# A change to a kernel

A Trainium2 kernel in raw Bass. Each change is traced through the code before it is run; then its result is given, and at the end why.

## The inputs

From the reference program:

~~~python
D_MODEL = 1024
BATCH = 1
SEQ = 512
DEPTH = 1
CHUNK = 64
RET_HEADS = 4
RET_QK_DIM = 256
RET_V_DIM = 256
RET_QK = RET_HEADS * RET_QK_DIM
RET_V = RET_HEADS * RET_V_DIM
POOL_WINDOWS = (2, 4, 8, 16)
POOL_GROUPS = 4
POOL_GROUP_DIM = 256
POOL_WIDTH = POOL_GROUPS * POOL_GROUP_DIM
N_BRANCH = 2
IN_WIDTH = 2 * RET_QK + 2 * RET_V + POOL_WIDTH + N_BRANCH * D_MODEL
D_FF = 2816
ROPE_BASE = 10000.0
NORM_EPS = 1e-6
FFN_RES_WEIGHT = 0.5
D_MIX = D_MODEL
D_CONV = D_MIX // 2
CONV_GROUPS = 8
CONV_GROUP_DIM = D_CONV // CONV_GROUPS
CONV_WIDTH = 3
GDN_HEADS = 4
GDN_HEAD_DIM = (D_MIX - D_CONV) // GDN_HEADS
GDN_WIDTH = GDN_HEADS * GDN_HEAD_DIM
GDN_CONV_WIDTH = 4
GDN_CHUNK = 64
D_IN_PROJ = 3 * D_CONV + 4 * GDN_WIDTH + 2 * GDN_HEADS
_drawn_inputs = setup_inputs
def setup_inputs(seed=0):
    out = dict(first_inputs(seed))
    for name, value in second_inputs(seed + 1).items():
        if name != "x":
            out[name + "_2"] = value
    return out
def setup_inputs(seed=0):
    import zlib
    import numpy as np
    out = dict(_drawn_inputs(seed))
    spreads = {}
    factors = {'norm_ffn1': 3.792,
     'norm_mix': 2.679,
     'gate_bias': 8.0,
     'pool_scale': 4.948,
     'norm_ffn2': 5.662,
     'gdn_dt_bias_2': 64.0,
     'gdn_out_norm_2': 3.844,
     'ffn2_norm_2': 3.477,
     'gdn_A_log_2': 8.0}
    for name, (base, spread) in spreads.items():
        noise = np.random.default_rng([zlib.crc32(name.encode()), seed]).standard_normal(out[name].shape)
        drawn = base * np.exp(spread * noise) if base else spread * noise
        out[name] = __import__('jax').numpy.asarray(drawn.astype(out[name].dtype))
    for name, factor in factors.items():
        out[name] = (out[name] * factor).astype(out[name].dtype)
    return out
~~~

## The kernel

This version passes the check below. Parts that the changes do not touch are left out, as marked.

~~~python
from contextlib import ExitStack
import numpy as np
import concourse.bass as bass
from concourse import mybir
F32 = mybir.dt.float32
F32R = mybir.dt.float32r
ALU = mybir.AluOpType
ACT = mybir.ActivationFunctionType
P = 128
S = 512
D = 1024
KD = D // P
# ... lines 13 to 21 left out
SLOTS = 4
LIMIT = 211968
LEAD = 2
TILES = 8
# ... lines 26 to 93 left out
BANKED = ("ab", "turnab", "cum", "turnk", "turnv", "rows", "kk", "qk", "turnl", "turna", "turnx", "first", "second",
# ... lines 95 to 99 left out
RING = {job: int(bank) for job, bank in zip([job for job in PE_ORDER if job[0] in BANKED and job not in
                                             [("ab", (part,)) for part in range(1, 4)]], BANKS)}
VEC = {}
NV = 0
# ... lines 104 to 115 left out
LANES = NT // 2
# ... lines 117 to 128 left out
def build(nc, weights, x_t, vectors, const0, const1, const2, out):
    with ExitStack() as ctx:
        top = [0]
        def sbuf_at(name, offset, shape, dt=F32):
            with ExitStack() as c:
                if offset:
                    c.enter_context(nc.sbuf_tensor(name + "_below", [P, offset // 4], F32))
                t = c.enter_context(nc.sbuf_tensor(name, [P] + list(shape), dt))
            size = 4 * int(np.prod(shape))
            top[0] = max(top[0], offset + size)
            return t, offset + (size + 31) // 32 * 32
        def sem(name):
            return ctx.enter_context(nc.semaphore(name))
        at = 0
        h, at = sbuf_at("h", at, [KD, S])
        x_hi, at = sbuf_at("x_hi", at, [KD, S], F32R)
        x_lo, at = sbuf_at("x_lo", at, [KD, S], F32R)
        w_raw, _ = sbuf_at("w_raw", at, [SLOTS, TILES * P])
        w_lo, at = sbuf_at("w_lo", at, [SLOTS, TILES * P], F32R)
        w_hi, at = sbuf_at("w_hi", at, [SLOTS, TILES * P], F32R)
        square_r, _ = sbuf_at("square_r", at, [2, S], F32R)
        square, at = sbuf_at("square", at, [2, S])
        sumsq, at = sbuf_at("sumsq", at, [S])
        root, at = sbuf_at("root", at, [8])
        inv, at = sbuf_at("inv", at, [8])
        rstd, at = sbuf_at("rstd", at, [S])
        vec, at = sbuf_at("vec", at, [NV])
        cst, at = sbuf_at("cst", at, [NC0])
        rtok, at = sbuf_at("rtok", at, [8])
        w_ab, at = sbuf_at("w_ab", at, [KD, 16], F32R)
        ones_r, at = sbuf_at("ones_r", at, [P], F32R)
        arena = (at + 2047) // 2048 * 2048
        hid_hi, a = sbuf_at("hid_hi", arena, [KF, S], F32R)
        hid_lo, a = sbuf_at("hid_lo", a, [KF, S], F32R)
        f_gate, a = sbuf_at("f_gate", a, [2, S])
        f_sig, a = sbuf_at("f_sig", a, [2, S])
        f_mul, a = sbuf_at("f_mul", a, [2, S])
        f_hid, a = sbuf_at("f_hid", a, [2, S])
        sumsq2, b = sbuf_at("sumsq2", a, [S])
        r_one, b = sbuf_at("r_one", b, [S])
        square2_r, _ = sbuf_at("square2_r", b, [2, S], F32R)
        square2, b = sbuf_at("square2", b, [2, S])
        assert b <= LIMIT
        pooled_hi, half = sbuf_at("pooled_hi", arena, [KD, S], F32R)
        pooled_lo, b = sbuf_at("pooled_lo", half, [KD, S], F32R)
        merged1, half = sbuf_at("merged1", arena, [KD, S])
        qk, a = sbuf_at("qk", half, [4, S])
        r_raw, a = sbuf_at("r_raw", a, [2, S])
        silu_g, a = sbuf_at("silu_g", a, [2, S])
        assert a == b
        merged_hi, a = sbuf_at("merged_hi", half, [KD, S], F32R)
        merged_lo, b = sbuf_at("merged_lo", a, [KD, S], F32R)
        v_tok, a = sbuf_at("v_tok", a, [NT, D])
        mix_hi, a = sbuf_at("mix_hi", a, [KD, S], F32R)
        mix_lo, a = sbuf_at("mix_lo", a, [KD, S], F32R)
        p_raw, b = sbuf_at("p_raw", a, [2, PADP + S])
        p_sum, b = sbuf_at("p_sum", b, [2, PADP + S])
        p_out, pool_end = sbuf_at("p_out", b, [2, S])
# ... lines 187 to 191 left out
        final_hi, _ = sbuf_at("final_hi", arena, [4, S], F32R)
        pair_lt, _ = sbuf_at("pair_lt", arena + 2 * 4 * S, [LANES, S])
        pair_y, _ = sbuf_at("pair_y", arena + 4 * 4 * S, [LANES, S])
        pair_v, _ = sbuf_at("pair_v", arena + 6 * 4 * S, [LANES, S])
# ... lines 196 to 198 left out
        pair_x, _ = sbuf_at("pair_x", a, [LANES, S])
        pair_p, _ = sbuf_at("pair_p", a + 2 * 4 * S, [LANES, S])
        z_t, a = sbuf_at("z_t", a, [HEADS, S])
        lower_x, a = sbuf_at("lower_x", a, [HEADS, S])
        gdn_hi, _ = sbuf_at("gdn_hi", a, [HEADS, S], F32R)
        y_inv_t, a = sbuf_at("y_inv_t", a, [HEADS, S])
        gdn_lo, _ = sbuf_at("gdn_lo", a, [HEADS, S], F32R)
# ... lines 206 to 223 left out
        mixb = [ctx.enter_context(nc.psum_tensor(f"mixb{i}", [P, S], F32)) for i in range(3)]
# ... lines 225 to 266 left out
        summed = sem("summed")
        rooted = sem("rooted")
        inverted = sem("inverted")
        normed = sem("normed")
        spread = sem("spread")
        c_normed = sem("c_normed")
        f_sig_done = sem("f_sig_done")
        f_step = sem("f_step")
        f_mul_done = sem("f_mul_done")
        hid_hi_done = sem("hid_hi_done")
        hid_done = sem("hid_done")
        chained = sem("chained")
        sq2_done = sem("sq2_done")
        sq2_summed = sem("sq2_summed")
        h_chain = sem("h_chain")
# ... lines 282 to 286 left out
        pool_out_done = sem("pool_out_done")
        pooled_hi_done = sem("pooled_hi_done")
        pooled_done = sem("pooled_done")
        m_sig_done = sem("m_sig_done")
        mix_hi_done = sem("mix_hi_done")
        mix_done = sem("mix_done")
        rotated = sem("rotated")
        g_ready = sem("g_ready")
        scores_done = sem("scores_done")
        weighted = sem("weighted")
        av_done = sem("av_done")
        ret_copied = sem("ret_copied")
        ret_normed = sem("ret_normed")
        tok_turned = sem("tok_turned")
# ... lines 301 to 406 left out
        NORM = [("norm_ffn1", None, None), ("norm_mix", "ffn0_out", 0.5), ("norm_ffn2", "mix_out", 1.0),
# ... lines 408 to 412 left out
        def _(sp):
# ... lines 414 to 427 left out
            for t in range(2):
                half = slice(t * S // 2, (t + 1) * S // 2)
                for i, m in enumerate(LAST_ORDER):
# ... lines 431 to 434 left out
                    sp.dma_start(out[:, m, half], h[:, m, half]).then_inc(stored, 16)
            sp.wait_ge(stored, 2 * 16 * KD)
        @block.tensor
        def _(pe):
            def product(slot, j, bank, hi, lo, start, stop):
                w = slice(j * P, (j + 1) * P)
# ... lines 441 to 448 left out
            def dense(n, a, hi, lo, middle=None, tiles=None, at=3, later=None):
                take_block(n)
                take_bank(a)
                for k in range(KD):
                    if tiles:
                        pe.wait_ge(tiles, k + 1)
                    last = product(n % SLOTS, k, acc[a % 4][:, :], hi[:, k, :], lo[:, k, :], k == 0, k == KD - 1)
                    if k == at and middle:
                        middle()
                    if k == 4 and later:
                        later()
                last.then_inc(block_done, 1)
            def norm_sum(name, sources, wait, value):
                pe.wait_ge(wait, value)
                if SUM[name]:
                    pe.wait_ge(rooted, SUM[name])
                if name == "ret0":
# ... lines 466 to 469 left out
            def split_sum(name, pair=None):
                pair = square_r if pair is None else pair
# ... lines 472 to 478 left out
                pe.matmul(sums[:, :], ones_r[:, :], pair[:, 1, :], start=True, stop=False)
                pe.matmul(sums[:, :], ones_r[:, :], pair[:, 0, :], start=False, stop=True).then_inc(summed, 1)
            def token_turn(name):
                pe.wait_ge(normed, WIDE[name] + 1)
                for t in range(NT):
                    last = pe.transpose(sums[:, t:t + 1], rstd[0:1, t * P:(t + 1) * P], ident[0:1, 0:1])
                last.then_inc(tok_turned, 1)
            def ffn(f):
                first, out0 = FIRST[f"ffn{f}_in"], OUT0[f"ffn{f}_in"]
                r = FFN_NORM[f]
                for k in range(KD):
# ... lines 490 to 495 left out
                    last = product(0, k, acc[0][:, :], x_hi[:, k, :], x_lo[:, k, :], k == 0, k == KD - 1)
                last.then_inc(block_done, 1)
                dense(first + 1, out0 + 1, x_hi, x_lo, middle=(lambda: split_sum(f"norm{r}")) if f else None,
                      at={1: 2, 2: 0, 3: 4}.get(f, 0))
                if f == 2:
                    split_sum("norm3b", square2_r)
                dense(first + 2, out0 + 2, x_hi, x_lo, middle=None if f else lambda: split_sum("norm0"))
                dense(first + 3, out0 + 3, x_hi, x_lo)
                with pe.Fori(1, 2 * KF // SLOTS) as i:
                    for b in range(SLOTS):
                        pe.wait_ge(lo_split, SLOTS * i + (first + b + 1))
                        pe.wait_ge(drained, SLOTS * i + (out0 + b - 3))
                        for k in range(KD):
                            last = product(b, k, acc[b][:, :], x_hi[:, k, :], x_lo[:, k, :], k == 0, k == KD - 1)
# ... lines 510 to 530 left out
            def last_sum(t):
# ... lines 532 to 537 left out
                for i in (2 * t, 2 * t + 1):
                    tokens = slice(i * P, (i + 1) * P)
# ... lines 540 to 542 left out
            def last_spread(t):
                pe.wait_ge(tail_dve, TAIL_DVE["inverse", t])
                for bank in (mixb[t], mixb[2]):
# ... lines 546 to 550 left out
            def last_tile(n, a):
                for t in range(2):
                    half = slice(t * S // 2, (t + 1) * S // 2)
                    take_bank(a + t)
                    for k in range(KF):
# ... lines 556 to 559 left out
                        last = product((n + part) % SLOTS, k % TILES, acc[(a + t) % 4][:, half], hid_hi[:, k, half],
                                       hid_lo[:, k, half], k == 0, k == KF - 1)
# ... lines 562 to 583 left out
            def take(job, semaphore, value):
                at = RING[job]
                if at in emptied:
                    pe.wait_ge(*emptied[at])
                elif at < 2:
                    pe.wait_ge(drained, OUT0["gdn"])
                emptied[at] = (semaphore, value)
# ... lines 591 to 783 left out
            stages = dict(d=piece, norm=norm_four, tok=token_four, ab=ab, turnab=turn_ab, cum=cum, qsum=q_sum,
                          turnk=turn_k, turnv=turn_v, rows=rows, kk=key_products, qk=query_products, turnl=turn_l,
# ... lines 786 to 790 left out
            for k in range(KD):
# ... lines 792 to 795 left out
                last = product(n % SLOTS, k, acc[a % 4][:, :], x_hi[:, k, :], x_lo[:, k, :], k == 0, k == KD - 1)
            last.then_inc(block_done, 1)
            split_sum("norm1")
            for j in range(1, 4):
                dense(n + j, a + j, x_hi, x_lo)
                if j == 2:
                    token_turn("norm1")
            def values(half):
                n, a = FIRST[("v", "v2")[half]], OUT0[("v", "v2")[half]]
                for part in range(4):
                    b = n + part
                    take_block(b)
                    for kk in range(2):
                        k = 2 * part + kk
                        w = slice(kk * S, (kk + 1) * S)
                        for t in range(NT):
                            x = slice(t * P, (t + 1) * P)
                            if k == 0:
                                take_bank(a + t)
                            pe.matmul(acc[t][:, :], x_hi[:, k, x], w_hi[:, b % SLOTS, w], start=k == 0, stop=False)
                            pe.matmul(acc[t][:, :], x_lo[:, k, x], w_hi[:, b % SLOTS, w], start=False, stop=False)
                            last = pe.matmul(acc[t][:, :], x_hi[:, k, x], w_lo[:, b % SLOTS, w], start=False,
# ... lines 818 to 822 left out
            for j in range(4):
                dense(FIRST["pool_in2"] + j, OUT0["pool_in2"] + j, x_hi, x_lo)
# ... lines 825 to 837 left out
            for hd in range(HEADS):
                b, o = n + 6 * hd, a + 6 * hd
                for j in range(2):
                    dense(b + j, o + j, x_hi, x_lo)
                if hd:
                    split_sum(f"ret{hd - 1}")
                for j in range(2, 5):
                    dense(b + j, o + j, x_hi, x_lo)
                def scores(i):
                    if i >= 2:
                        pe.wait_ge(weighted, 4 * hd + i - 1)
                    elif hd:
                        pe.wait_ge(ret_copied, 2 * hd)
                    for d in range(2):
                        last = pe.matmul(mixb[i % 2][:, 0:S - i * P], qk[:, 2 + d, i * P:(i + 1) * P],
                                         qk[:, d, i * P:S], start=d == 0, stop=d == 1)
                    last.then_inc(scores_done, 1)
                def later_scores():
                    scores(2)
                    scores(3)
                def early_scores():
                    pe.wait_ge(rotated, 4 * (hd + 1))
                    scores(0)
                    scores(1)
                dense(b + 5, o + 5, x_hi, x_lo, middle=early_scores, later=later_scores, at=0)
                for e in range(2):
                    if e == 0 and hd:
                        pe.wait_ge(ret_copied, 2 * hd - 1)
                    bank = mixb[2] if e == 0 else mixb[0]
                    col = hd * DK + e * P
                    for i in range(NT):
                        if e == 0:
# ... lines 870 to 910 left out
        def _(act):
            def split(n):
                if n < NB:
                    slot = n % SLOTS
                    act.wait_ge(loaded[slot], 16 * (n // SLOTS + 1))
                    act.activation(w_hi[:, slot, :], w_raw[:, slot, :], ACT.Copy).then_inc(hi_split, 1)
            def split_in_loop(b, turn):
                slot = b % SLOTS
                act.wait_ge(loaded[slot], 16 * turn + 16 * (b // SLOTS + 1))
                act.activation(w_hi[:, slot, :], w_raw[:, slot, :], ACT.Copy).then_inc(hi_split, 1)
            def residual(r, m):
                gain, phase, _ = NORM[r]
# ... lines 923 to 929 left out
                if gain:
                    act.activation(x_hi[:, m, :], h[:, m, :], ACT.Copy, scale=vcol(gain, m)).then_inc(x_hi_done, 1)
# ... lines 932 to 935 left out
                if r == 6:
                    act.activation(h[:, m, :], h[:, m, :], ACT.Copy, scale=vcol("final_norm_2", m)).then_inc(y_scaled, 1)
            def last_tile():
                m = KD - 1
                act.wait_ge(sq_summed, 7 * KD - 2)
                for t in range(2):
                    half = slice(t * S // 2, (t + 1) * S // 2)
                    act.wait_ge(tail_dve, TAIL_DVE["h", t])
                    act.activation(square[:, 1, half], h[:, m, half], ACT.Square).then_inc(tail_act, 1)
                    act.activation(h[:, m, half], h[:, m, half], ACT.Copy, scale=vcol("final_norm_2", m)).then_inc(y_scaled, 1)
# ... lines 946 to 949 left out
                    act.activation(rstd[:, half], mixb[2][:, 0:S // 2], ACT.Copy).then_inc(tail_act, 1)
            def round_sum(name, whole, semaphore, value, pair=None):
                pair = square_r if pair is None else pair
                act.wait_ge(semaphore, value)
                act.activation(pair[:, 1, :], whole, ACT.Copy).then_inc(sum_hi, 1)
# ... lines 955 to 961 left out
            def ffn(f):
# ... lines 963 to 967 left out
                        split_in_loop(b + LEAD, turn)
                def turn_of(i):
                    q0 = 2 * i
                    turn = i + first // SLOTS
                    for u in range(2):
                        half_pair(2 * u, i, turn, u)
                        act.wait_ge(drained, 2 * q0 + (out0 + 2 * u + 1))
                        act.activation(f_sig[:, u, :], f_gate[:, u, :], ACT.Sigmoid).then_inc(f_sig_done, 1)
                        half_pair(2 * u + 1, i, turn, u)
                        act.wait_ge(drained, 2 * q0 + (out0 + 2 * u + 2))
                        act.activation(hid_hi[:, q0 + u, :], f_hid[:, u, :], ACT.Copy).then_inc(hid_hi_done, 1)
                r = FFN_NORM[f]
                if f:
                    round_norm(r)
                if f:
# ... lines 983 to 988 left out
                take_root(f"norm{r}", 1.0 / D, r_one[:, :] if f == 2 else rstd[:, :])
                if f == 2:
                    act.wait_ge(h_chain, 1)
                    act.activation(rstd[:, :], rstd[:, :], ACT.Sqrt, scale=1.0 / D, bias=eps).then_inc(rooted, 1)
                split(first + 2 + LEAD)
                for u in range(2):
                    act.wait_ge(drained, out0 + 2 * u + 1)
                    act.activation(f_sig[:, u, :], f_gate[:, u, :], ACT.Sigmoid).then_inc(f_sig_done, 1)
                    if u:
                        split(first + 2 * u + 1 + LEAD)
                    act.wait_ge(drained, out0 + 2 * u + 2)
                    act.activation(hid_hi[:, u, :], f_hid[:, u, :], ACT.Copy).then_inc(hid_hi_done, 1)
                with act.Fori(1, 2 * KF // SLOTS) as i:
                    turn_of(i)
                first, r = FIRST[f"ffn{f}_out"], [1, 3, 4, 6][f]
# ... lines 1004 to 1010 left out
            def gated_mix(phase, sig0):
                first, out0 = FIRST[phase], OUT0[phase]
                branch = 0 if phase == "ret_up" else 1
                for j, (kind, m) in enumerate(GATED):
                    split(first + j + LEAD)
                    if kind == "gate":
# ... lines 1017 to 1020 left out
                        act.activation(m_sig[:, m % 2, :], m_tmp[:, m % 2, :], ACT.Sigmoid,
# ... lines 1022 to 1024 left out
                    elif phase == "ret_up":
                        act.wait_ge(merged_sum, m + 1)
                        act.activation(merged_hi[:, m, :], merged1[:, m, :], ACT.Copy).then_inc(merged_hi_done, 1)
            def ret_tail_root(hd):
                take_root(f"ret{hd}", 1.0 / DK, sumsq[:, :])
            def ret_tail_split(hd):
                for e in range(2):
                    act.wait_ge(ret_gated, 2 * hd + e + 1)
                    act.activation(mix_hi[:, 2 * hd + e, :], r_raw[:, e, :], ACT.Copy).then_inc(mix_hi_done, 1)
# ... lines 1034 to 1036 left out
            act.activation(w_hi[:, 0, 0:BEGIN], w_raw[:, 0, 0:BEGIN], ACT.Copy).then_inc(w_hi_begun, 1)
            act.wait_ge(tables_loaded, 16)
            for i, (begin, end) in enumerate(X_PARTS):
                act.wait_ge(x_loaded[i], 16)
                for m in range(begin, end):
                    act.activation(x_hi[:, m, :], h[:, m, :], ACT.Copy, scale=vcol("norm_ffn1", m)).then_inc(x_hi_done, 1)
                if i == 0:
                    act.wait_ge(loaded[0], 16)
                    act.activation(w_hi[:, 0, BEGIN:], w_raw[:, 0, BEGIN:], ACT.Copy).then_inc(hi_split, 1)
            split(1)
            for m in range(KD):
                if m >= 4:
                    act.wait_ge(sq_summed, m - 3)
                pair = square if m % 4 < 2 else square2
                act.activation(pair[:, m % 2, :], h[:, m, :], ACT.Square).then_inc(sq_done, 1)
# ... lines 1052 to 1054 left out
            act.activation(ones_r[:, :], ones, ACT.Copy).then_inc(ones_done, 1)
            ffn(0)
            n, a = FIRST["pool_in"], OUT0["pool_in"]
            def pooled_split(j):
                act.wait_ge(pool_out_done, j + 1)
                act.activation(pooled_hi[:, j, :], p_out[:, j % 2, :], ACT.Copy).then_inc(pooled_hi_done, 1)
            for j in range(16):
                split(n + j + LEAD)
                if j == 0:
                    round_norm(1)
                    take_root("norm1", 1.0 / D, rstd[:, :])
# ... lines 1066 to 1068 left out
            for g in range(4):
                split(n + g + LEAD)
                act.wait_ge(block_done, n + g + 1)
                for m in range(2):
                    j = 2 * g + m
                    act.activation(mix_hi[:, j, :], acc[(a + j) % 4][:, :], ACT.Copy,
# ... lines 1075 to 1077 left out
            for hd in range(HEADS):
                b, o = n + 6 * hd, a + 6 * hd
                split(b + LEAD)
                split(b + 1 + LEAD)
                if hd:
                    round_ret(hd - 1)
                    ret_tail_root(hd - 1)
                split(b + 2 + LEAD)
                split(b + 3 + LEAD)
                for e in range(2):
                    split(b + 4 + e + LEAD)
                    if hd and e == 0:
                        ret_tail_split(hd - 1)
                    act.wait_ge(drained, o + 4 + e + 1)
                    act.activation(m_sig[:, e, :], m_tmp[:, e, :], ACT.Sigmoid).then_inc(m_sig_done, 1)
                for e in range(2):
                    act.wait_ge(av_done, 2 * hd + e + 1)
                    if hd:
                        act.wait_ge(mix_done, 2 * hd - 1 + e)
                    bank = mixb[2] if e == 0 else mixb[0]
                    act.activation(r_raw[:, e, :], bank[:, :], ACT.Copy)
# ... lines 1099 to 1104 left out
            act.activation(w_ab[:, :, 0:8], vcol("w_ab", 0, 64).rearrange("p (k n) -> p k n", k=KD),
                           ACT.Copy).then_inc(wab_hi, 1)
# ... lines 1107 to 1110 left out
            ring = [acc[2], acc[3]] + mixb
# ... lines 1112 to 1117 left out
            def norm_root(i):
                take_root("norm4", 1.0 / D, rstd[:, :])
            def ab_copy(i):
                act.wait_ge(ab_done, 1)
                act.activation(c_gate[0:16, 0, :], ring[RING["ab", (0,)]][0:16, :], ACT.Copy).then_inc(ab_copied, 1)
            def ab_functions(i):
                act.wait_ge(ab_ready, 1)
                act.activation(sm("beta"), sm("beta"), ACT.Sigmoid)
                act.activation(sm("neg_a")[:, 0:4], vcol("A_log", 0, 4), ACT.Exp)
                step(act.activation(sm("u"), sm("nz"), ACT.Exp))
                act.activation(sm("w"), sm("u"), ACT.Copy, bias=1.0)
                act.activation(sm("lnw"), sm("u"), ACT.Ln, bias=one).then_inc(ab_act, 1)
            def cum_functions(i):
                bank = ring[RING["cum", (0,)]]
                act.wait_ge(ab_done, 3)
                act.activation(sm("cum"), bank[:, 0:16], ACT.Copy)
                act.activation(sm("total"), bank[:, 16:32], ACT.Copy)
# ... lines 1135 to 1139 left out
            def silu(s):
# ... lines 1141 to 1151 left out
                act.activation(out, source, ACT.Silu).then_inc(silu_done, 1)
# ... lines 1153 to 1160 left out
            def key_diagonal(c):
                act.wait_ge(k_diag, c + 1)
                for hd in range(HEADS):
                    tile = pair_of(pair_p, c % 2)[:, hd, :]
                    last = act.activation(tile, tile, ACT.Copy, accum_out=sm("nk")[:, 4 * c + hd:4 * c + hd + 1])
                last.then_inc(k_norm2, 1)
            def key_copy(hd):
                act.wait_ge(k_turned, hd + 1)
                act.activation(k_tk[:, :, hd, :], bank_of("turnk", hd)[:, 0:NT - 1, :], ACT.Copy).then_inc(k_copied, 1)
# ... lines 1170 to 1172 left out
            def scores_turned(c):
                act.wait_ge(a_turned, c + 1)
                act.activation(chunk(decay_a, c), bank_of("turna", c), ACT.Copy).then_inc(at_copied, 1)
            def new_copy(c):
                act.wait_ge(vn_done, c + 1)
                act.activation(v_tk[:, c, :, :], bank_of("vn", c), ACT.Copy).then_inc(vn_copied, 1)
            def query_scale(c):
# ... lines 1180 to 1182 left out
                for hd in range(HEADS):
                    last = act.activation(chunk(lower_x, c)[:, hd, :], bank[:, hd, :], ACT.Copy,
# ... lines 1185 to 1196 left out
            def out_hi(c):
                act.wait_ge(o_gated, c + 1)
                act.activation(chunk(gdn_hi, c), chunk(z_t, c), ACT.Copy).then_inc(o_hi, 1)
# ... lines 1200 to 1208 left out
            def conv_widen(i):
                act.wait_ge(inverted, i + 1)
                wide = square[:, i % 2, :].rearrange("p (t n) -> p t n", t=2 * NT)
                act.activation(wide, inv[:, 0:8].unsqueeze(2).to_broadcast([P, 2 * NT, 64]), ACT.Copy).then_inc(c_wide, 1)
# ... lines 1213 to 1226 left out
            def conv_hi(i):
# ... lines 1228 to 1231 left out
                act.activation(final_hi[:, i, :], c_y[:, i % 2, :], ACT.Copy).then_inc(c_hi, 1)
# ... lines 1233 to 1244 left out
            for m in range(KD):
                act.wait_ge(drained, a + m + 1)
                act.activation(x_hi[:, m, :], h[:, m, :], ACT.Copy, scale=vcol("ffn2_norm_2", m)).then_inc(x_hi_done, 1)
# ... lines 1248 to 1255 left out
        def _(dve):
            step = counter(dve, dve_step)
            def split(n):
                if n < NB:
                    slot = n % SLOTS
                    dve.wait_ge(hi_split, n + 1)
                    dve.tensor_tensor(w_lo[:, slot, :], w_raw[:, slot, :], w_hi[:, slot, :].bitcast(F32),
                                      ALU.subtract).then_inc(lo_split, 1)
            def residual(r, m):
# ... lines 1265 to 1277 left out
                if gain:
                    dve.wait_ge(x_hi_done, KD * [0, 1, 2, 3, 4, 5][r] + m + 1)
                    dve.scalar_tensor_tensor(x_lo[:, m, :], h[:, m, :], vcol(gain, m), x_hi[:, m, :].bitcast(F32),
                                             ALU.mult, ALU.subtract).then_inc(x_done, 1)
            def rest_sum(name, whole, pair=None):
                pair = square_r if pair is None else pair
                dve.wait_ge(sum_hi, SPLIT[name] + 1)
                dve.tensor_tensor(pair[:, 0, :], whole, pair[:, 1, :].bitcast(F32), ALU.subtract).then_inc(sum_lo, 1)
# ... lines 1286 to 1293 left out
            def last_tile():
                m, a = KD - 1, OUT0["ffn3_out"] + KD - 1
                def evacuate_half(t):
                    half = slice(t * S // 2, (t + 1) * S // 2)
# ... lines 1298 to 1303 left out
                def scaled(t, tiles):
                    half = slice(t * S // 2, (t + 1) * S // 2)
                    dve.wait_ge(tail_pe, TAIL_PE["spread", t])
                    for i in tiles:
                        dve.wait_ge(y_scaled, i + 1 if i < m else KD + t)
                        dve.tensor_tensor(h[:, i, half], mixb[t][:, 0:S // 2], h[:, i, half], ALU.mult).then_inc(y_ready, 1)
# ... lines 1310 to 1324 left out
            def ffn(f):
# ... lines 1326 to 1337 left out
                if f == 2:
                    dve.wait_ge(summed, SUM["norm3b"] + 1)
                    step(dve.tensor_tensor(rstd[:, :], sums[:, :], r_one[:, :], ALU.mult))
                    dve.tensor_tensor(rstd[:, :], rstd[:, :], r_one[:, :], ALU.mult).then_inc(h_chain, 1)
                    invert_root("norm3b", rstd[:, :])
                    step(dve.tensor_tensor(rstd[:, :], rstd[:, :], r_one[:, :], ALU.mult))
                for u in range(2):
                    dve.wait_ge(block_done, first + 2 * u + 1)
                    dve.tensor_tensor(f_gate[:, u, :], acc[2 * u][:, :], rstd[:, :], ALU.mult).then_inc(drained, 1)
                    split(first + u + 2 + LEAD)
                    dve.wait_ge(block_done, first + 2 * u + 2)
                    dve.wait_ge(f_mul_done, KF * f + u + 1)
                    dve.tensor_tensor(f_hid[:, u, :], acc[2 * u + 1][:, :], f_mul[:, u, :],
                                      ALU.mult).then_inc(drained, 1)
                with dve.Fori(1, 2 * KF // SLOTS) as i:
                    for u in range(2):
                        for b in (2 * u, 2 * u + 1):
                            slot = (b + LEAD) % SLOTS
                            dve.wait_ge(hi_split, SLOTS * i + (first + b + LEAD + 1))
                            dve.tensor_tensor(w_lo[:, slot, :], w_raw[:, slot, :], w_hi[:, slot, :].bitcast(F32),
                                              ALU.subtract).then_inc(lo_split, 1)
# ... lines 1359 to 1362 left out
                            else:
                                dve.wait_ge(f_mul_done, 2 * i + (KF * f + u + 1))
# ... lines 1365 to 1374 left out
            def gated_mix(phase, sig0):
                first, out0 = FIRST[phase], OUT0[phase]
                for j, (kind, m) in enumerate(GATED):
# ... lines 1378 to 1385 left out
                    if kind == "gate":
# ... lines 1387 to 1390 left out
                        dve.tensor_tensor(m_tmp[:, m % 2, :], bank, rstd[:, :], ALU.mult).then_inc(drained, 1)
# ... lines 1392 to 1398 left out
                    else:
# ... lines 1400 to 1404 left out
                        dve.tensor_tensor(merged_lo[:, m, :], merged1[:, m, :], merged_hi[:, m, :].bitcast(F32),
                                          ALU.subtract).then_inc(merged_done, 1)
# ... lines 1407 to 1411 left out
            def ret_tail_split(hd):
                for e in range(2):
                    j = 2 * hd + e
                    dve.wait_ge(mix_hi_done, KD + j + 1)
                    dve.tensor_tensor(mix_lo[:, j, :], r_raw[:, e, :], mix_hi[:, j, :].bitcast(F32),
                                      ALU.subtract).then_inc(mix_done, 1)
            dve.wait_ge(w_hi_begun, 1)
            dve.tensor_tensor(w_lo[:, 0, 0:BEGIN], w_raw[:, 0, 0:BEGIN], w_hi[:, 0, 0:BEGIN].bitcast(F32),
                              ALU.subtract).then_inc(w_lo_begun, 1)
            dve.wait_ge(tables_loaded, 16)
            for m in range(KD):
                residual(0, m)
                if m == 0:
                    dve.wait_ge(hi_split, 1)
                    dve.tensor_tensor(w_lo[:, 0, BEGIN:], w_raw[:, 0, BEGIN:], w_hi[:, 0, BEGIN:].bitcast(F32),
                                      ALU.subtract).then_inc(lo_split, 1)
            split(1)
            for m in range(KD):
                dve.wait_ge(sq_done, m + 1)
                pair = square if m % 4 < 2 else square2
                if m == 0:
                    dve.tensor_copy(sumsq[:, :], pair[:, 0, :]).then_inc(sq_summed, 1)
                else:
                    dve.wait_ge(sq_summed, m)
                    dve.tensor_tensor(sumsq[:, :], sumsq[:, :], pair[:, m % 2, :], ALU.add).then_inc(sq_summed, 1)
# ... lines 1437 to 1440 left out
            def pooled_split(j):
                dve.wait_ge(pooled_hi_done, j + 1)
                dve.tensor_tensor(pooled_lo[:, j, :], p_out[:, j % 2, :], pooled_hi[:, j, :].bitcast(F32),
                                  ALU.subtract).then_inc(pooled_done, 1)
            for b in range(16):
                half, j = b // 8, 4 * (b // 8) + b % 4
                if b != 1:
                    split(n + b + LEAD)
                if b == 0:
                    rest_norm(1)
                    split(n + 1 + LEAD)
                    invert_root("norm1", rstd[:, :])
# ... lines 1453 to 1455 left out
                if b % 8 < 4:
# ... lines 1457 to 1459 left out
                    dve.tensor_tensor(p_raw[:, j % 2, PADP:], acc[(a + b) % 4][:, :], rstd[:, :],
                                      ALU.mult).then_inc(drained, 1)
                elif b % 4 == 3:
                    for t in range(NT):
                        if t < NT - 1:
                            dve.wait_ge(v_bank, (NT - 1) * half + t + 1)
                        else:
                            dve.wait_ge(block_done, n + b + 1)
                        dve.tensor_scalar(v_tok[:, t, half * S:(half + 1) * S], acc[t][:, :], rtok[:, t:t + 1], None,
# ... lines 1469 to 1472 left out
            for g in range(4):
                split(n + g + LEAD)
                for m in range(2):
                    j = 2 * g + m
                    dve.wait_ge(mix_hi_done, j + 1)
                    dve.scalar_tensor_tensor(mix_lo[:, j, :], acc[(a + j) % 4][:, :], vcol("pool_scale", j),
                                             mix_hi[:, j, :].bitcast(F32), ALU.mult, ALU.subtract).then_inc(drained, 1)
            gated_mix("pool_up", 0)
            n, a = FIRST["heads"], OUT0["heads"]
            dve.wait_ge(k1_loaded, 16)
            cos, sin = k1c[:, C_COS:C_COS + S], k1c[:, C_SIN:C_SIN + S]
            step(dve.tensor_tensor(cos, cos, rstd[:, :], ALU.mult))
            step(dve.tensor_tensor(sin, sin, rstd[:, :], ALU.mult))
            for hd in range(HEADS):
                b, o = n + 6 * hd, a + 6 * hd
                def rotate(pair):
                    w = 2 * hd + pair
                    split(b + 2 * pair + LEAD)
                    split(b + 2 * pair + 1 + LEAD)
                    if hd and pair == 0:
                        add_ret(hd - 1)
                        rest_ret(hd - 1)
                    dve.wait_ge(block_done, b + 2 * pair + 2)
                    first, second = (acc[(o + 2 * pair + i) % 4][:, :] for i in range(2))
                    if w:
                        dve.wait_ge(rotated, 2 * w)
# ... lines 1499 to 1508 left out
                for e in range(2):
# ... lines 1510 to 1514 left out
                        dve.wait_ge(g_ready, 2 * hd - 1 + e)
                    else:
                        dve.wait_ge(m_sig_done, 8)
                    dve.tensor_tensor(m_tmp[:, e, :], acc[(o + 4 + e) % 4][:, :], rstd[:, :],
                                      ALU.mult).then_inc(drained, 1)
                    if e == 0:
                        if hd:
                            dve.wait_ge(av_done, 2 * hd)
                        for i in range(NT):
                            dve.wait_ge(scores_done, 4 * hd + i + 1)
                            off, width = scored_at(i), S - i * P
                            dve.tensor_tensor(scored[:, off:off + width], mixb[i % 2][:, 0:width],
# ... lines 1527 to 1534 left out
            dve.tensor_tensor(w_ab[:, :, 8:16], vcol("w_ab", 0, 64).rearrange("p (k n) -> p k n", k=KD),
                              w_ab[:, :, 0:8].bitcast(F32), ALU.subtract).then_inc(wab_done, 1)
# ... lines 1537 to 1539 left out
            ring = [acc[2], acc[3]] + mixb
# ... lines 1541 to 1546 left out
            def norm_inverse(i):
                invert_root("norm4", rstd[:, :])
            def norm_square(i):
                step(dve.tensor_tensor(rstd2[:, :], rstd[:, :], rstd[:, :], ALU.mult))
# ... lines 1551 to 1585 left out
            def left(i):
                dve.wait_ge(ab_act, 2)
                dve.tensor_tensor(sm("e_left"), sm("total"), sm("cum"), ALU.subtract).then_inc(ab_ready, 1)
# ... lines 1589 to 1595 left out
                dve.tensor_tensor(sm("read"), sm("beta_n2"), sm("e_cum"), ALU.mult).then_inc(k_scaled, 1)
# ... lines 1597 to 1600 left out
            def evacuate(j):
# ... lines 1602 to 1604 left out
                bank, scale = acc[j % 2][:, :], rstd[:, :]
# ... lines 1606 to 1652 left out
            def rows(c):
# ... lines 1654 to 1656 left out
                dve.tensor_tensor(e, per_head("cum", c), bank_of("rows", c), ALU.subtract).then_inc(row_used, 1)
# ... lines 1658 to 1672 left out
            def scores(c):
                dve.wait_ge(qk_done, c + 1)
                dve.wait_ge(l_raw, c + 1)
                dve.tensor_tensor(chunk(decay_a, c), bank_of("qk", c), chunk(decay_a, c), ALU.mult).then_inc(a_done, 1)
# ... lines 1677 to 1694 left out
            def next_inverse(lane, i):
                dve.wait_ge(yp_done[lane], i + 1)
                dve.wait_ge(y_step[lane], i + 1)
                dve.tensor_tensor(pair_of(pair_v, lane), pair_of(pair_v, lane), bank_of("second", lane, i),
                                  ALU.subtract).then_inc(y_step[lane], 1)
# ... lines 1700 to 1720 left out
            def read_state(c):
# ... lines 1722 to 1725 left out
                dve.tensor_tensor(v_tk[:, c, :, :], v_tk[:, c, :, :], chunk(level_mp, c), ALU.subtract).then_inc(r_done, 1)
# ... lines 1727 to 1762 left out
            def out_lo(c):
                dve.wait_ge(o_hi, c + 1)
                dve.tensor_tensor(chunk(gdn_lo, c), chunk(z_t, c), chunk(gdn_hi, c).bitcast(F32),
                                  ALU.subtract).then_inc(o_split, 1)
# ... lines 1767 to 1794 left out
            def conv_lo(i):
# ... lines 1796 to 1799 left out
                dve.tensor_tensor(final_lo[:, 3 - i, :], c_y[:, i % 2, :], final_hi[:, i, :].bitcast(F32),
                                  ALU.subtract).then_inc(c_split, 1)
# ... lines 1802 to 1810 left out
            def mixed_lo(m):
                dve.wait_ge(x_hi_done, KD * 5 + m + 1)
                dve.scalar_tensor_tensor(x_lo[:, m, :], h[:, m, :], vcol("ffn2_norm_2", m), x_hi[:, m, :].bitcast(F32),
                                         ALU.mult, ALU.subtract).then_inc(x_done, 1)
# ... lines 1815 to 1828 left out
        def _(pool):
# ... lines 1830 to 1847 left out
                                           ALU.add).then_inc(sq2_summed, 1)
            def ffn(f):
                out0 = OUT0[f"ffn{f}_in"]
                with pool.Fori(0, KF // 2) as i:
                    for u in range(2):
                        q = 2 * i + (KF * f + u)
                        pool.wait_ge(f_sig_done, q + 1)
                        pool.tensor_tensor(f_mul[:, u, :], f_gate[:, u, :], f_sig[:, u, :], ALU.mult).then_inc(f_step, 1)
                        pool.wait_ge(f_step, q + 1)
                        pool.tensor_tensor(f_mul[:, u, :], f_mul[:, u, :], rstd[:, :], ALU.mult).then_inc(f_mul_done, 1)
                        pool.wait_ge(hid_hi_done, q + 1)
                        pool.tensor_tensor(hid_lo[:, 2 * i + u, :], f_hid[:, u, :], hid_hi[:, 2 * i + u, :].bitcast(F32),
                                           ALU.subtract).then_inc(hid_done, 1)
                if f == 2:
                    for m in range(KD):
                        pool.tensor_tensor(h[:, m, :], h[:, m, :], r_one[:, :], ALU.mult).then_inc(h_final, 1)
                r = [1, 3, 4, 6][f]
                for m in range(KD if f < 3 else KD - 1):
                    add_square(r, m)
                if f == 3:
                    for t in range(2):
                        half = slice(t * S // 2, (t + 1) * S // 2)
                        pool.wait_ge(tail_act, TAIL_ACT["copy", t])
                        for m in POOL_LAST:
                            pool.wait_ge(y_scaled, m + 1)
                            pool.tensor_tensor(h[:, m, half], h[:, m, half], rstd[:, half], ALU.mult).then_inc(y_ready2, 1)
# ... lines 1874 to 1879 left out
            for j in range(8):
# ... lines 1881 to 1892 left out
                pool.tensor_tensor(p_out[:, u, :], p_out[:, u, :], p_raw[:, u, PADP:],
                                   ALU.subtract).then_inc(pool_out_done, 1)
# ... lines 1895 to 1899 left out
            for hd in range(HEADS):
                o = a + 6 * hd
                for pair in range(2):
                    pool.wait_ge(drained, o + 2 * pair + 1)
                    pool.tensor_tensor(qk[:, 2 * pair, :], rot[:, 0, :], rot[:, 1, :], ALU.subtract).then_inc(rotated, 1)
                    pool.wait_ge(drained, o + 2 * pair + 2)
                    pool.tensor_tensor(qk[:, 2 * pair + 1, :], rot[:, 2, :], rot[:, 3, :], ALU.add).then_inc(rotated, 1)
# ... lines 1907 to 1949 left out
def _weights(v):
# ... lines 1951 to 1969 left out
    for half in range(2):
        yield w[:, :, :, half].transpose(0, 2, 1, 3, 4).reshape(4, P, TILES, P)
# ... lines 1972 to 1986 left out
def _constants():
# ... lines 1988 to 1992 left out
    half = P
# ... lines 1994 to 1997 left out
    for hd in range(HEADS):
# ... lines 1999 to 2026 left out
~~~

## The check

Each version is built for the chip and then run in the instruction-level simulator with its race detector on. The run must end, and the outputs must be finite and agree with the reference within bounds. A version can fail by a data race, a semaphore race, a deadlock, NaN or inf, wrong values, a read of memory that it has not written, or a refusal by the build. The simulator fills memory that was never written with NaN and refuses most reads of bytes that still belong to an earlier tile.

## Change 1, to the kernel above

~~~diff
--- before.py
+++ after.py
@@ -172,11 +172,13 @@
         pooled_hi, half = sbuf_at("pooled_hi", arena, [KD, S], F32R)
         pooled_lo, b = sbuf_at("pooled_lo", half, [KD, S], F32R)
         merged1, half = sbuf_at("merged1", arena, [KD, S])
+        qk_lo, _ = sbuf_at("qk_lo", half, [4, S], F32R)
         qk, a = sbuf_at("qk", half, [4, S])
         r_raw, a = sbuf_at("r_raw", a, [2, S])
         silu_g, a = sbuf_at("silu_g", a, [2, S])
         assert a == b
         merged_hi, a = sbuf_at("merged_hi", half, [KD, S], F32R)
+        qk_hi, _ = sbuf_at("qk_hi", a, [4, S], F32R)
         merged_lo, b = sbuf_at("merged_lo", a, [KD, S], F32R)
         v_tok, a = sbuf_at("v_tok", a, [NT, D])
         mix_hi, a = sbuf_at("mix_hi", a, [KD, S], F32R)
@@ -291,6 +293,8 @@
         mix_hi_done = sem("mix_hi_done")
         mix_done = sem("mix_done")
         rotated = sem("rotated")
+        rot_hi = sem("rot_hi")
+        rot_lo = sem("rot_lo")
         g_ready = sem("g_ready")
         scores_done = sem("scores_done")
         weighted = sem("weighted")
@@ -455,7 +459,7 @@
                     last = product(n % SLOTS, k, acc[a % 4][:, :], hi[:, k, :], lo[:, k, :], k == 0, k == KD - 1)
                     if k == at and middle:
                         middle()
-                    if k == 4 and later:
+                    if k == 5 and later:
                         later()
                 last.then_inc(block_done, 1)
             def norm_sum(name, sources, wait, value):
@@ -848,18 +852,20 @@
                         pe.wait_ge(weighted, 4 * hd + i - 1)
                     elif hd:
                         pe.wait_ge(ret_copied, 2 * hd)
+                    bank, key = mixb[i % 2][:, 0:S - i * P], slice(i * P, (i + 1) * P)
                     for d in range(2):
-                        last = pe.matmul(mixb[i % 2][:, 0:S - i * P], qk[:, 2 + d, i * P:(i + 1) * P],
-                                         qk[:, d, i * P:S], start=d == 0, stop=d == 1)
+                        pe.matmul(bank, qk_hi[:, 2 + d, key], qk_hi[:, d, i * P:S], start=d == 0, stop=False)
+                        pe.matmul(bank, qk_hi[:, 2 + d, key], qk_lo[:, d, i * P:S], start=False, stop=False)
+                        last = pe.matmul(bank, qk_lo[:, 2 + d, key], qk_hi[:, d, i * P:S], start=False, stop=d == 1)
                     last.then_inc(scores_done, 1)
                 def later_scores():
                     scores(2)
                     scores(3)
                 def early_scores():
-                    pe.wait_ge(rotated, 4 * (hd + 1))
+                    pe.wait_ge(rot_lo, 4 * (hd + 1))
                     scores(0)
                     scores(1)
-                dense(b + 5, o + 5, x_hi, x_lo, middle=early_scores, later=later_scores, at=0)
+                dense(b + 5, o + 5, x_hi, x_lo, middle=early_scores, later=later_scores, at=3)
                 for e in range(2):
                     if e == 0 and hd:
                         pe.wait_ge(ret_copied, 2 * hd - 1)
@@ -1084,10 +1090,17 @@
                     ret_tail_root(hd - 1)
                 split(b + 2 + LEAD)
                 split(b + 3 + LEAD)
+                def round_pair(pair):
+                    for i in (2 * pair, 2 * pair + 1):
+                        act.wait_ge(rotated, 4 * hd + i + 1)
+                        act.activation(qk_hi[:, i, :], qk[:, i, :], ACT.Copy).then_inc(rot_hi, 1)
+                round_pair(0)
                 for e in range(2):
                     split(b + 4 + e + LEAD)
                     if hd and e == 0:
                         ret_tail_split(hd - 1)
+                    if e == 0:
+                        round_pair(1)
                     act.wait_ge(drained, o + 4 + e + 1)
                     act.activation(m_sig[:, e, :], m_tmp[:, e, :], ACT.Sigmoid).then_inc(m_sig_done, 1)
                 for e in range(2):
@@ -1485,10 +1498,17 @@
             step(dve.tensor_tensor(sin, sin, rstd[:, :], ALU.mult))
             for hd in range(HEADS):
                 b, o = n + 6 * hd, a + 6 * hd
+                def rest_pair(pair):
+                    for i in (2 * pair, 2 * pair + 1):
+                        dve.wait_ge(rot_hi, 4 * hd + i + 1)
+                        dve.tensor_tensor(qk_lo[:, i, :], qk[:, i, :], qk_hi[:, i, :].bitcast(F32),
+                                          ALU.subtract).then_inc(rot_lo, 1)
                 def rotate(pair):
                     w = 2 * hd + pair
                     split(b + 2 * pair + LEAD)
                     split(b + 2 * pair + 1 + LEAD)
+                    if pair:
+                        rest_pair(0)
                     if hd and pair == 0:
                         add_ret(hd - 1)
                         rest_ret(hd - 1)
@@ -1518,6 +1538,7 @@
                     dve.tensor_tensor(m_tmp[:, e, :], acc[(o + 4 + e) % 4][:, :], rstd[:, :],
                                       ALU.mult).then_inc(drained, 1)
                     if e == 0:
+                        rest_pair(1)
                         if hd:
                             dve.wait_ge(av_done, 2 * hd)
                         for i in range(NT):
~~~

### Trace

1. The diff, hunk by hunk.
 - Allocation: `qk_lo` [4, S] F32R at `half`; `qk_hi` [4, S] F32R at `a`, just before `merged_lo`.
 - Semaphores `rot_hi` and `rot_lo`.
 - `dense`: the `later` callback moves from k == 4 to k == 5.
 - `scores`: two F32 matmuls become six F32R matmuls into `mixb[i % 2]`; `early_scores` waits on `rot_lo` and moves from k = 0 to k = 3.
 - ACT: `round_pair(0)` and `round_pair(1)` read `qk`, write `qk_hi` and increment `rot_hi`.
 - DVE: `rest_pair(0)` in `rotate(1)` and `rest_pair(1)` after the e = 0 drain write `qk_lo` and increment `rot_lo`.

2. Addresses relative to `arena`. [KD, S] is 8 * 512 * 4 = 16384 bytes and [4, S] is 8192. `merged1` is 0..16384, so `half` = 16384. `qk` is 16384..24576, `r_raw` ends at 28672 and `silu_g` at 32768, which meets `assert a == b`. `qk_lo` has exactly the bytes of `qk`. `merged_hi, a` gives `a` = 32768, so `qk_hi` is 32768..40960. `qk_hi` discards its end offset, so no total grows.

3. Does the alias of `qk_lo` on `qk` lose data? `rest_pair` computes `qk_lo[:, i, :]` from `qk[:, i, :]` minus `qk_hi[:, i, :]`, element over the same element. Input and output ranges coincide exactly, without a shift. ACT has finished reading `qk` for slot i, since `rot_hi` reaches 4*hd + i + 1 on completion of its copy. The PE no longer reads `qk` under its F32 name in `scores`. The in-place write is sound.

4. Can Pool overwrite `qk` for the next head while the PE reads `qk_lo`? Pool waits for `drained` at o + 2*pair + 1 of head hd+1. DVE issues that drain only after its loop of `scores_done` waits up to 4*hd + 4, which cover all four score groups of head hd. Closed.

5. Who else owns 32768..49152? `merged_lo, b = sbuf_at("merged_lo", a, ...)` changes b, not a. The next line is `v_tok, a = sbuf_at("v_tok", a, [NT, D])`, so `v_tok` also starts at 32768, with size 4 * 1024 * 4 = 16384. Thus `qk_hi` covers `v_tok[:, 0, :]` and `v_tok[:, 1, :]` completely. `qk_hi[:, 0, :]` is `v_tok[:, 0, 0:512]`, `qk_hi[:, 1, :]` is `v_tok[:, 0, 512:1024]`, and slots 2 and 3 are `v_tok[:, 1, :]`.

6. Is `v_tok` dead when `qk_hi` is written? `v_tok` is filled in the pool_in section, at b = 7 (half 0, columns 0..511) and b = 15 (half 1, columns 512..1023), by `dve.tensor_scalar(v_tok[:, t, half * S:(half + 1) * S], acc[t]...)`. These are the value projections for all four heads. Their use is the weighted sum in the heads loop: `col = hd * DK + e * P`, then `for i in range(NT)`, finishing with `av_done`. The matmul line itself is left out. The printed setup selects 128 of the 1024 value columns and a token tile i, which is the shape of `v_tok`; no other value buffer or copy of it is printed. `merged_lo`, another owner, is written only in `ret_up`, after the heads, which is why it could share with `v_tok` and why `qk_hi` cannot.

7. First trip, hd = 0. ACT runs `round_pair(0)` once `rotated` is 1 and 2, which replaces all values of tokens 0..127. `round_pair(1)` at `rotated` 3 and 4 replaces tokens 128..255. The PE's `early_scores` waits for `rot_lo` >= 4, which follows `rot_hi` 4, and the AV matmuls come after. For e = 0, i = 0 they read `v_tok[:, 0, 0:128]`, which now holds rounded rotated queries. This order is fixed on every schedule. Heads 1, 2 and 3 overwrite the same bytes again; columns 256..1023 are already lost in head 0.

8. Is it a race instead? In head 0, the DVE writes of `v_tok` precede its later drains, which Pool awaits before `rotated`, which ACT awaits. The AV reads follow through `rot_lo`. For head 1, ACT has passed `act.wait_ge(av_done, 2 * hd + e + 1)` for values 1 and 2, so head 0's AV reads have ended before `qk_hi` is rewritten. In head 3 the same holds. The overlap is ordered, so it shows as values and not as a race.

9. Deadlock check for hd = 0. ACT's `round_pair(0)` needs the DVE drains o+1 and o+2, which need blocks b and b+1; the DVE splits b+2 and b+3 precede that. `rotate(1)` splits b+4 and b+5, then `rest_pair(0)` needs `rot_hi` 2, already attainable. `round_pair(1)` needs drain o+4, from block b+3, available from those splits. `rest_pair(1)` follows drain o+5, from block b+4. The PE inside block b+5 waits at k = 3 for `rot_lo` 4; its own block is needed by none of these. At k = 5 `scores(2)` waits for `weighted` 1, which depends on `scores(0)` issued at k = 3. No cycle appears in printed lines; in the middle heads `ret_tail_split(hd - 1)` depends on omitted lines.

10. Counts: `rot_hi` and `rot_lo` each rise by 4 per head on one engine, to 16 in the last. Each is incremented only by compute instructions of one engine, so different increments cannot race.

11. Operands: `qk_hi` and `qk_lo` are written as F32R by ACT and DVE and read as F32R by the PE. Score widths are 512, 384, 256 and 128 fp32 columns, inside one bank. The first of the six has start set, the last has stop. The Trainium skill's PSUM page has the first matmul of a group clear the bits of its whole bank; the `acc` group open between k = 3 and k = 4 is in another bank than `mixb[0]` and `mixb[1]`. The interleave is harmless.

12. Size of the error: half of the token tiles feed wrong values into every head. All queries attend causally to tokens 0..255, so every retention output is affected, and those outputs enter the mix through `mix_hi`. The overwritten data are finite rotated products, so no NaN is expected. RMS normalisation rescales but does not restore direction.

13. Weighing: the overwrite of `v_tok` by `qk_hi` is certain on every schedule, while no race, cycle or illegal operand was found in printed lines. The forecast is a finished run whose output disagrees with the reference. The remaining doubt is the omitted AV line.

Verdict before the run: it gives wrong values (chance of passing: 4 in 100).

### Result

The version read memory that it had not written, or went out of bounds.

~~~text
RuntimeError: Attempt to read data for sbuf tensor v_tok (id: 80) accessed memory that's potentially conflicting with
  - qk_hi (line 136, 
~~~

## Trying a fix

Steps 5 to 7 hold: the message names `v_tok` (id 80) as the tensor read and `qk_hi` as the conflict. Line 136 is the allocation in `sbuf_at`; the text is cut there. `qk_hi` needs 8192 bytes that are dead in every head; slots 6 and 7 of `mix_hi` and `mix_lo` suffice.

~~~diff
--- before.py
+++ after.py
@@ -179,9 +179,10 @@
         assert a == b
         merged_hi, a = sbuf_at("merged_hi", half, [KD, S], F32R)
-        qk_hi, _ = sbuf_at("qk_hi", a, [4, S], F32R)
         merged_lo, b = sbuf_at("merged_lo", a, [KD, S], F32R)
         v_tok, a = sbuf_at("v_tok", a, [NT, D])
         mix_hi, a = sbuf_at("mix_hi", a, [KD, S], F32R)
         mix_lo, a = sbuf_at("mix_lo", a, [KD, S], F32R)
+        def qk_hi(i, cols):
+            return (mix_hi if i < 2 else mix_lo)[:, KD - 2 + i % 2, cols]
         p_raw, b = sbuf_at("p_raw", a, [2, PADP + S])
         p_sum, b = sbuf_at("p_sum", b, [2, PADP + S])
@@ -855,7 +856,8 @@
                     bank, key = mixb[i % 2][:, 0:S - i * P], slice(i * P, (i + 1) * P)
                     for d in range(2):
-                        pe.matmul(bank, qk_hi[:, 2 + d, key], qk_hi[:, d, i * P:S], start=d == 0, stop=False)
-                        pe.matmul(bank, qk_hi[:, 2 + d, key], qk_lo[:, d, i * P:S], start=False, stop=False)
-                        last = pe.matmul(bank, qk_lo[:, 2 + d, key], qk_hi[:, d, i * P:S], start=False, stop=d == 1)
+                        query = qk_hi(d, slice(i * P, S))
+                        pe.matmul(bank, qk_hi(2 + d, key), query, start=d == 0, stop=False)
+                        pe.matmul(bank, qk_hi(2 + d, key), qk_lo[:, d, i * P:S], start=False, stop=False)
+                        last = pe.matmul(bank, qk_lo[:, 2 + d, key], query, start=False, stop=d == 1)
                     last.then_inc(scores_done, 1)
                 def later_scores():
@@ -1094,5 +1096,5 @@
                     for i in (2 * pair, 2 * pair + 1):
                         act.wait_ge(rotated, 4 * hd + i + 1)
-                        act.activation(qk_hi[:, i, :], qk[:, i, :], ACT.Copy).then_inc(rot_hi, 1)
+                        act.activation(qk_hi(i, slice(0, S)), qk[:, i, :], ACT.Copy).then_inc(rot_hi, 1)
                 round_pair(0)
                 for e in range(2):
@@ -1502,5 +1504,5 @@
                     for i in (2 * pair, 2 * pair + 1):
                         dve.wait_ge(rot_hi, 4 * hd + i + 1)
-                        dve.tensor_tensor(qk_lo[:, i, :], qk[:, i, :], qk_hi[:, i, :].bitcast(F32),
+                        dve.tensor_tensor(qk_lo[:, i, :], qk[:, i, :], qk_hi(i, slice(0, S)).bitcast(F32),
                                           ALU.subtract).then_inc(rot_lo, 1)
                 def rotate(pair):
~~~

The rounded queries and keys leave `v_tok` alone. The `pool_up` reads of the mix slots end before `rotated` starts, and head 3 fills slots 6 and 7 with its outputs only after `av_done`, which follows its scores. No space total grows. What remains is risk: a left-out buffer or read on those slots during the heads, or a wait cycle through the omitted Pool lines. Passing is more likely than not. Chance of passing: 80 in 100.

The patched version passed the check.

The run confirms that the check passes once the rounded queries and keys leave `v_tok`; it was not run on a chip. The patch cures the fault and keeps the whole split. It gives up only a separate named buffer. "Dead in every head" rested partly on left-out lines: the call that splits the last head's outputs into slots 6 and 7 is not printed. No run tested the moved callbacks alone.

## Why change 1 failed

The rule that decides the case, inferred from the message and in line with the check's description, is that most reads of bytes last written under another tensor's name are refused. The reader is likely the weighted-value matmul of head 0; the excerpt names no instruction. Before the change, in the printed lines nothing else wrote those bytes between the fill and the last read of `v_tok`.

A chip would be harmed (not run): it has no tensor names and would multiply the weights by rounded queries and keys in place of the values of tokens 0 to 255.

The trace in hindsight. The forecast was wrong in its letter only. Steps 5 to 7 found the bytes and the order. Step 12 then assumed that the run would go on: "The overwritten data are finite rotated products, so no NaN is expected", and step 13 predicted "a finished run whose output disagrees with the reference". The check section says that the simulator "refuses most reads of bytes that still belong to an earlier tile". Step 8's finding that the accesses are ordered rules out a race, yet it leaves that refusal standing, and the refusal comes before any output can be compared.

Step 12 overstates one point: "All queries attend causally to tokens 0..255". Key tile i is scored only against queries from `i * P` on, so queries 0 to 127 never meet the keys of tokens 128 to 255. Its conclusion stands, since every query attends at least to token 0. The patched version keeps the six matmuls and both callbacks and passes, which agrees with the steps that found no cycle and no illegal operand.

To carry over. When a change places a new buffer over bytes that other tensors use, list every tensor whose byte range overlaps it, whatever offset that tensor starts from. Check that none of them has shared bytes written before the new writes and read after them without being written again in between, and check the new buffer's own reads against the others' writes in the same way. If one fails, this simulator refuses most such reads before any value is compared.
